# A change to a kernel

A Trainium2 kernel in Tile. Each change is traced through the code before it is run; then its result is given, and at the end why.

## The inputs

From the reference program:

~~~python
D_MODEL = 1024
BATCH = 1
SEQ = 512
DEPTH = 2
N_MIXERS = 2
N_A = (DEPTH + 1) // 2
N_B = DEPTH // 2
M_HEADS = 8
M_QK_DIM = 64
M_V_DIM = D_MODEL // M_HEADS
M_CHUNK = 64
M_F_BIAS_LO = 3.0
M_F_BIAS_HI = 6.0
M_IN_WIDTH = 2 * M_HEADS * M_QK_DIM + 2 * D_MODEL + 4 * M_HEADS
DILATED_GROUPS = ((128, 1), (512, 4), (2048, 16))
N_GROUPS = len(DILATED_GROUPS)
A_HEADS = 8
A_HEAD_DIM = D_MODEL // A_HEADS
A_IN_WIDTH = N_GROUPS * 3 * A_HEADS * A_HEAD_DIM
ROPE_DIM = A_HEAD_DIM // 4
ROPE_THETA = 500000.0
NEG_INF = -1e30
FFN_HIDDEN = -(-(8 * D_MODEL) // (3 * 256)) * 256
PLE_DIM = 256
EPS = 1e-6
kernel_name = "hybrid_mlstm_dilated_attn_encoder"
_first_inputs = setup_inputs
_narrow_inputs = setup_inputs
~~~

The reference program's inputs, by name, type and shape:

~~~text
x: float32 [1, 512, 1024]
p: float32 [2, 1, 512, 256]
positions: int32 [1, 512]
norm_mix: float32 [2, 1024]
a_w_in: float32 [1, 1024, 3104]
a_gate_bias: float32 [1, 32]
a_head_norm: float32 [1, 8, 128]
a_w_out: float32 [1, 1024, 1024]
b_w_in: float32 [1, 1024, 9216]
b_w_out: float32 [1, 1024, 1024]
norm_ffn: float32 [2, 1024]
w_gate: float32 [2, 1024, 2816]
w_up: float32 [2, 1024, 2816]
w_down: float32 [2, 2816, 1024]
norm_ple: float32 [2, 1024]
ple_gate: float32 [2, 1024, 1024]
ple_proj: float32 [2, 256, 1024]
final_norm: float32 [1024]
~~~

## The kernel

This version passes the check below.

~~~python
import math
from contextlib import ExitStack
import numpy as np
import concourse.bass as bass
import concourse.tile as tile
from concourse import mybir
from concourse._compat import with_exitstack
from concourse.masks import make_identity
F32 = mybir.dt.float32
F32R = mybir.dt.float32r
I32 = mybir.dt.int32
AF = mybir.ActivationFunctionType
ALU = mybir.AluOpType
AX = mybir.AxisListType
PSUM = bass.MemoryType.PSUM
DRAM = bass.MemoryType.DRAM
S, D, P = 512, 1024, 128
KT = D // P
NH = 8
FF = 2816
JT = FF // P
EPS = 1e-6
NEG = -1e30
WST = 3
@with_exitstack
def encoder_kernel(
    ctx: ExitStack,
    tc: tile.TileContext,
    x: bass.AP,
    p: bass.AP,
    positions: bass.AP,
    norm_mix: bass.AP,
    a_w_in: bass.AP,
    a_gate_bias: bass.AP,
    a_head_norm: bass.AP,
    a_w_out: bass.AP,
    b_w_in: bass.AP,
    b_w_out: bass.AP,
    norm_ffn: bass.AP,
    w_gate: bass.AP,
    w_up: bass.AP,
    w_down: bass.AP,
    norm_ple: bass.AP,
    ple_gate: bass.AP,
    ple_proj: bass.AP,
    final_norm: bass.AP,
    out: bass.AP,
    stop: str = "",
    dbg=None,
):
    nc = tc.nc
    V, A, G, T = nc.vector, nc.scalar, nc.gpsimd, nc.tensor
    cst = ctx.enter_context(tc.tile_pool(name="cst", bufs=1))
    up = ctx.enter_context(tc.tile_pool(name="up", bufs=1))
    wp = ctx.enter_context(tc.tile_pool(name="wp", bufs=1))
    sm = ctx.enter_context(tc.tile_pool(name="sm", bufs=1))
    pp = ctx.enter_context(tc.tile_pool(name="pp", bufs=1, space=PSUM))
    dr = ctx.enter_context(tc.tile_pool(name="dr", bufs=1, space=DRAM))
    cnt = [0]
    def nm(s):
        cnt[0] += 1
        return f"{s}_{cnt[0]}"
    def ut(shape=(P, S), dt=F32, tag="u", bufs=62):
        return up.tile(list(shape), dt, tag=tag, name=nm(tag), bufs=bufs)
    def small(shape, tag, bufs=2, dt=F32):
        return sm.tile(list(shape), dt, tag=tag, name=nm(tag), bufs=bufs)
    def ps(tag="pj", shape=(P, S), bufs=3):
        return pp.tile(list(shape), F32, tag=tag, name=nm(tag), bufs=bufs)
    def f(t):
        return t.bitcast(F32)
    def a_tile(t, i):
        return t[:, i * P:(i + 1) * P]
    def b_tile(t, r):
        return t[:, r::4]
    def tok_b(t):
        return t.rearrange("p (u r) -> p r u", r=4)
    def b_ord(t):
        return t.rearrange("p (r u) -> p r u", r=4)
    def wload(src, r0, nk, c0, ncol=256):
        stg = wp.tile([P, KT, 256], F32, tag="wst", name=nm("wst"), bufs=WST)
        nc.sync.dma_start(
            stg[:, :nk, :ncol],
            src[r0:r0 + nk * P, c0:c0 + ncol].rearrange("(k p) c -> p k c", p=P))
        return stg
    def wsplit(src, shape, eng=V):
        hi = wp.tile(list(shape), F32R, tag="wh", name=nm("wh"), bufs=3)
        lo = wp.tile(list(shape), F32R, tag="wl", name=nm("wl"), bufs=3)
        A.copy(hi, src)
        eng.tensor_tensor(lo, src, f(hi), op=ALU.subtract)
        return hi, lo
    def wcols(stg, nk, c, eng=V):
        return wsplit(stg[:, :nk, c * P:(c + 1) * P], (P, nk, P), eng)
    def mm3(o, ah, al, bh, bl, start, stop_):
        T.matmul(o, ah, bh, start=start, stop=False)
        T.matmul(o, ah, bl, start=False, stop=False)
        T.matmul(o, al, bh, start=False, stop=stop_)
    ident = cst.tile([P, P], F32, name="ident")
    make_identity(nc, ident)
    ones = cst.tile([P, 1], F32, name="ones")
    V.memset(ones, 1.0)
    warm = small((P, 1), "warm", 1)
    A.copy(warm, ones)
    hT = [cst.tile([P, S], F32, name=f"hT{k}") for k in range(KT)]
    NW_MIX, NW_FFN, NW_PLE, NW_HEAD = 0, 16, 32, 48
    nrow, nrow2 = ut((16, P)), ut((40, P))
    nw = cst.tile([P, 56], F32, name="nw")
    def norm_cols(rows, c0):
        t = ps("s", (P, rows.shape[0]), 3)
        T.transpose(t, rows, ident[:rows.shape[0], :rows.shape[0]])
        V.tensor_copy(nw[:, c0:c0 + rows.shape[0]], t)
    xt = [[None] * 2 for _ in range(4)]
    for hf in range(2):
        for i in range(4):
            if 4 * hf + i == 2:
                nc.sync.dma_start(nrow, norm_mix.rearrange("l (k p) -> (l k) p", p=P))
            t = ut()
            nc.sync.dma_start(t, x[0, i * P:(i + 1) * P, hf * 512:(hf + 1) * 512])
            xt[i][hf] = t
    for idx, src in enumerate((norm_ffn, norm_ple)):
        nc.sync.dma_start(nrow2[16 * idx:16 * idx + 16, :], src.rearrange("l (k p) -> (l k) p", p=P))
    nc.sync.dma_start(nrow2[32:40, :], a_head_norm.rearrange("l k p -> (l k) p"))
    norm_cols(nrow, 0)
    class Norm:
        def __init__(self, wcol):
            self.wcol = wcol
            self.xh, self.xl = [], []
            self.q = None
            self.rcol = None
        def add(self, k, square=True):
            h = hT[k]
            w = nw[:, self.wcol + k:self.wcol + k + 1]
            hi, lo = ut(dt=F32R), ut(dt=F32R)
            A.activation(hi, h, AF.Copy, scale=w)
            V.scalar_tensor_tensor(lo, h, w, f(hi), op0=ALU.mult, op1=ALU.subtract)
            self.xh.append(hi)
            self.xl.append(lo)
            if square:
                self.square(k)
        def square(self, k):
            s = ut()
            A.activation(s, hT[k], AF.Square)
            if self.q is None:
                self.q = s
            else:
                (G if k < KT - 1 else V).tensor_tensor(self.q, self.q, s, op=ALU.add)
        def stats(self, btiles=False):
            sp = ps("s", (P, 8), 3)
            for i in range(4):
                T.matmul(sp[:, i:i + 1], a_tile(self.q, i), ones, start=True, stop=True)
                if btiles:
                    T.matmul(sp[:, 4 + i:5 + i], b_tile(self.q, i), ones, start=True, stop=True)
            self.rcol = rsqrt_cols(sp[:, :8 if btiles else 4], 8 if btiles else 4, 1.0 / D)
        def bcast(self, by_pe=False):
            if by_pe:
                bp = ps("s", (P, S), 3)
                for i in range(4):
                    T.matmul(bp[:, i * P:(i + 1) * P], self.rcol[:, i:i + 1].to_broadcast([P, P]), ident,
                             start=True, stop=True)
                self.rB = ut()
                V.tensor_copy(self.rB, bp)
                return
            d = dr.tile([S], F32, tag="rbd", name=nm("rbd"), bufs=2)
            nc.sync.dma_start(d.rearrange("(i p) -> p i", p=P), self.rcol[:, 0:4])
            self.rB = ut()
            nc.sync.dma_start(self.rB, d.partition_broadcast(P))
        def ra(self, i):
            return self.rcol[:, i:i + 1]
        def rb(self, r):
            return self.rcol[:, 4 + r:5 + r]
    nhalf = cst.tile([P, 8], F32, name="nhalf")
    G.memset(nhalf, -0.5)
    def rsqrt_cols(src, n, scale):
        ms = small((P, n), f"ms{n}")
        V.tensor_scalar(ms, src, scale, EPS, op0=ALU.mult, op1=ALU.add)
        r = small((P, n), f"rs{n}")
        t = small((P, n), f"rt{n}")
        G.tensor_tensor(r, ms, nhalf[:, :n], op=ALU.pow)
        G.tensor_tensor(t, r, r, op=ALU.mult)
        G.tensor_tensor(t, t, ms, op=ALU.mult)
        G.tensor_scalar(t, t, -0.5, 1.5, op0=ALU.mult, op1=ALU.add)
        G.tensor_tensor(r, r, t, op=ALU.mult)
        return r
    ssx = small((P, 2, 4), "ssx", 1)
    for hf in range(2):
        for i in range(4):
            t = ut()
            A.activation(t, xt[i][hf], AF.Square, accum_out=ssx[:, hf, i:i + 1])
    def done(tiles):
        for k, t in enumerate(tiles):
            nc.sync.dma_start(dbg[k * P:(k + 1) * P, :], t)
    NROW = 40
    keep = ut((NROW, S))
    G.memset(keep, 1.0)
    G.memset(keep[0:8].rearrange("p (i t) -> p i t", i=4)[:, :, 0:1], 0.0)
    G.memset(keep[32:40].rearrange("p (i t) -> p i t", i=4)[:, :, 127:128], 0.0)
    m = ut((NROW, S))
    c = ut((NROW, S))
    G.memset(m, 0.0)
    G.memset(c, 0.0)
    gs = cst.tile([NROW, 3, 4], F32, name="gs")
    G.memset(gs, 0.0)
    bm = ut()
    G.memset(bm, 0.0)
    n = Norm(NW_MIX)
    for k in range(KT):
        tp = ps("s", (P, S), 3)
        for r in range(4):
            T.transpose(tp[:, r * P:(r + 1) * P],
                        xt[r][k // 4][:, (k % 4) * P:(k % 4 + 1) * P], ident)
        V.tensor_copy(hT[k], tp)
        n.add(k, False)
        if k == 3:
            V.tensor_tensor(ssx[:, 0], ssx[:, 0], ssx[:, 1], op=ALU.add)
            n.rcol = rsqrt_cols(ssx[:, 0], 4, 1.0 / D)
    a_in = a_w_in[0]
    gsm = small((P, KT, 4, 8), "gsm", 1)
    nc.scalar.dma_start(gsm.rearrange("p k b c -> p k (b c)"),
                        a_in[:, 3072:3104].rearrange("(k p) c -> p k c", p=P))
    gst = wp.tile([P, KT, 256], F32, tag="wst", name="gst", bufs=WST)
    G.memset(gst[:, :, :P], 0.0)
    G.tensor_copy(gst[:, :, :P].rearrange("p k (b c) -> p k b c", b=4)[:, :, :, 0:8], gsm)
    gbias = cst.tile([NROW, 2], F32, name="gbias")
    G.memset(gbias, 0.0)
    for e in range(4):
        g0 = 32 * (e % 2)
        nc.scalar.dma_start(gbias[g0:g0 + 8, e // 2:e // 2 + 1],
                            a_gate_bias[:, 8 * e:8 * e + 8].rearrange("a e -> e a"))
    gh, gl = wcols(gst, KT, 0)
    gp = ps()
    for k in range(KT):
        mm3(gp, gh[:, k], gl[:, k], n.xh[k], n.xl[k], k == 0, k == KT - 1)
    n.bcast(by_pe=True)
    ig = ut((NROW, S))
    zf = ut((NROW, S))
    V.tensor_tensor(ig, gp[0:NROW], n.rB[0:NROW], op=ALU.mult)
    V.tensor_tensor(zf, gp[64:64 + NROW], n.rB[64:64 + NROW], op=ALU.mult)
    V.tensor_scalar(ig, ig, gbias[:, 0:1], None, op0=ALU.add)
    lf = ut((NROW, S))
    A.activation(lf, zf, AF.Abs, bias=gbias[:, 1:2])
    A.activation(lf, lf, AF.Exp, scale=-1.0)
    A.activation(lf, lf, AF.Ln, bias=1.0)
    V.tensor_scalar(zf, zf, gbias[:, 1:2], 0.0, op0=ALU.add, op1=ALU.min)
    V.tensor_tensor(lf, zf, lf, op=ALU.subtract)
    V.tensor_tensor_scan(c[0:8], keep[0:8], lf[0:8], 0.0, ALU.mult, ALU.add)
    V.tensor_tensor_scan(c[32:40, ::-1], keep[32:40, ::-1], lf[32:40, ::-1], 0.0, ALU.mult, ALU.add)
    V.tensor_tensor_scan(m[0:8], lf[0:8], ig[0:8], 0.0, ALU.add, ALU.max)
    V.tensor_tensor_scan(m[32:40, ::-1], lf[32:40, ::-1], ig[32:40, ::-1], 0.0, ALU.add, ALU.max)
    arow = ut((NROW, S))
    V.tensor_tensor(arow, c, m, op=ALU.subtract)
    ad = dr.tile([16, S], F32, name="ad")
    nc.sync.dma_start(ad[0:8], arow[0:8])
    nc.sync.dma_start(ad[8:16], arow[32:40])
    V.tensor_tensor(bm[0:NROW], ig, c, op=ALU.subtract)
    A.activation(bm[64:64 + NROW], m, AF.Exp, scale=-1.0)
    c4 = c.rearrange("p (i t) -> p i t", i=4)
    V.tensor_copy(gs[0:8, 0, :], c4[0:8, :, 127])
    V.tensor_copy(gs[32:40, 0, :], c4[32:40, :, 0])
    V.tensor_tensor(gs[0:8, 1, 0:3], gs[0:8, 0, 0:3], gs[0:8, 0, 1:4], op=ALU.add)
    V.tensor_tensor(gs[0:8, 2, 0:2], gs[0:8, 1, 0:2], gs[0:8, 0, 2:4], op=ALU.add)
    V.tensor_tensor(gs[32:40, 1, 1:4], gs[32:40, 0, 1:4], gs[32:40, 0, 0:3], op=ALU.add)
    V.tensor_tensor(gs[32:40, 2, 2:4], gs[32:40, 1, 2:4], gs[32:40, 0, 0:2], op=ALU.add)
    gx = ut((NROW, 12, NROW))
    V.tensor_tensor(gx, ident[:NROW, :NROW].unsqueeze(1).to_broadcast([NROW, 12, NROW]),
                    gs.rearrange("p d i -> p (d i)").unsqueeze(2).to_broadcast([NROW, 12, NROW]), op=ALU.mult)
    bcol = cst.tile([P, 5, 4, NROW], F32, name="bcol")
    amask = cst.tile([P, 2, P], F32, name="amask")
    G.memset(amask, 0.0)
    for d, sg in ((0, 1), (1, -1)):
        G.affine_select(out=amask[:, d, :], in_=amask[:, d, :], pattern=[[sg, P]], compare_op=ALU.is_ge,
                        fill=NEG, base=0, channel_multiplier=-sg)
    def rowload(src, c0, eng=V):
        stg = wload(src, 0, KT, c0)
        return [wsplit(stg[:, 4 * e:4 * e + 4, :], (P, 4, 256), eng) for e in range(2)]
    def rowproj(src, c0, xsl, evict, halves=None):
        halves = halves or rowload(src, c0)
        for i in range(4):
            o = ps("pj", (P, 256), 3)
            for k in range(KT):
                wh, wl = halves[k // 4]
                mm3(o, xsl(n.xh[k], i), xsl(n.xl[k], i), wh[:, k % 4], wl[:, k % 4], k == 0, k == KT - 1)
            evict(o, i)
    def pair_proj(pr):
        stg = wp.tile([P, KT, 256], F32, tag="wst", name=nm("wst"), bufs=WST)
        for e in range(2):
            nc.sync.dma_start(stg[:, :, e * P:(e + 1) * P],
                              a_in[:, 512 * e + P * pr:512 * e + P * pr + P].rearrange("(k p) c -> p k c", p=P))
        qk = []
        for e in range(2):
            wh, wl = wcols(stg, KT, e, V if pr else G)
            o = ps()
            for k in range(KT):
                mm3(o, wh[:, k], wl[:, k], n.xh[k], n.xl[k], k == 0, k == KT - 1)
            t = ut()
            V.tensor_tensor(t, o, n.rB, op=ALU.mult)
            for hh in range(2):
                own, oth = (slice(64 * g, 64 * g + 64) for g in (hh, 1 - hh))
                if e == 0:
                    hi, lo = ut(dt=F32R), ut(dt=F32R)
                    A.activation(hi[own], t[own], AF.Copy, scale=0.125)
                    A.activation(hi[oth], t[own], AF.Copy, scale=0.125)
                    V.scalar_tensor_tensor(lo[own], t[own], 0.125, f(hi[own]), op0=ALU.mult, op1=ALU.subtract)
                    V.scalar_tensor_tensor(lo[oth], t[own], 0.125, f(hi[own]), op0=ALU.mult, op1=ALU.subtract)
                    qk.append((hi, lo))
                else:
                    st = ut(dt=F32R)
                    A.copy(st[own], t[own])
                    V.tensor_tensor(st[oth], t[own], f(st[own]), op=ALU.subtract)
                    qk.append(st)
        vt = [ut((P, 2, P + 1)) for _ in range(4)]
        for i in range(4):
            G.memset(vt[i][:, :, P:P + 1], 1.0)
        rowproj(a_in, D + 256 * pr, a_tile, lambda o, i: A.activation(
            vt[i][:, :, 0:P], o.rearrange("p (h d) -> p h d", h=2), AF.Copy, scale=n.ra(i)),
            rowload(a_in, D + 256 * pr, V if pr else G))
        return qk, vt
    def gate_proj(pr):
        og = [ut((P, 2, 256)) for _ in range(2)]
        def o_evict(o, i):
            t = og[i // 2][:, i % 2]
            A.activation(t, o, AF.Sigmoid, scale=n.ra(i))
        rowproj(a_in, 2 * D + 256 * pr, a_tile, o_evict)
        return og
    late = {}
    def bcast_rows(h):
        rows = []
        for d in range(2):
            ab = ut()
            nc.sync.dma_start(ab, ad[8 * d + h].partition_broadcast(P))
            rows.append(ab.rearrange("p (i q) -> p i q", i=4))
        return rows
    mh, ml = [], []
    def mlstm_pair(pr, qk, vt):
        hs = [ut() for _ in range(2)]
        ssq = small((P, 2, 4), "ssq", 4)
        def weigh(hh):
            h = 2 * pr + hh
            rows = bcast_rows(h)
            (qh, ql), k = qk[hh], qk[2 + hh]
            pt = [[None] * 4, [None] * 4]
            for s in range(4):
                sp = ps("s", (P, S), 3)
                T.matmul(sp, k[:, s * P:(s + 1) * P], qh, start=True, stop=False)
                T.matmul(sp, k[:, s * P:(s + 1) * P], ql, start=False, stop=True)
                for d in range(2):
                    w = ut()
                    w4 = w.rearrange("p (i q) -> p i q", i=4)
                    e = 32 * d + h
                    late["pool"] = G.tensor_tensor(w4[:, s], rows[d][:, s], amask[:, d, :], op=ALU.add)
                    n_ = 3 - s if d == 0 else s
                    if n_:
                        js = slice(s + 1, 4) if d == 0 else slice(0, s)
                        g = bcol[:, 1:1 + n_, s, e] if d == 0 else bcol[:, n_:0:-1, s, e]
                        G.tensor_tensor(w4[:, js], rows[d][:, js], g.unsqueeze(2).to_broadcast([P, n_, P]), op=ALU.add)
                    lo, hi = (s * P, S) if d == 0 else (0, (s + 1) * P)
                    A.activation(w[:, lo:hi], w[:, lo:hi], AF.Exp, bias=bcol[:, 0, s, e:e + 1])
                    V.tensor_tensor(w[:, lo:hi], w[:, lo:hi], sp[:, lo:hi], op=ALU.mult)
                    pt[d][s] = w
            return pt
        def values_of(hh, pt):
            h = 2 * pr + hh
            for j in range(4):
                o = ps("o", (P, 2, P + 1), 2)
                for d in range(2):
                    ks = list(range(0, j + 1)) if d == 0 else list(range(j, 4))
                    for s in ks:
                        T.matmul(o[:, d, :], pt[d][s][:, j * P:(j + 1) * P], vt[s][:, hh, :],
                                 start=s == ks[0], stop=s == ks[-1])
                den = small((P, 2), "den", 4)
                V.scalar_tensor_tensor(den, o[:, :, P], -1.0, bcol[:, 4, j, h::32], op0=ALU.mult, op1=ALU.max)
                V.tensor_tensor(den, o[:, :, P], den, op=ALU.max)
                V.reciprocal(den, den)
                dst = hs[hh][:, j * P:(j + 1) * P]
                A.activation(dst, o[:, 0, 0:P], AF.Copy, scale=den[:, 0:1])
                V.scalar_tensor_tensor(dst, o[:, 1, 0:P], den[:, 1:2], dst, op0=ALU.mult, op1=ALU.add)
                sq = small((P, P), "sq", 2)
                A.activation(sq, dst, AF.Square, accum_out=ssq[:, hh, j:j + 1])
        pts = [weigh(0), weigh(1)]
        for hh in range(2):
            values_of(hh, pts[hh])
        return hs, ssq
    def finish_pair(pr, hs, ssq, og):
        rn = rsqrt_cols(ssq.rearrange("p h i -> p (h i)"), 8, 1.0 / P)
        for hh in range(2):
            h = 2 * pr + hh
            tp = ps("s", (P, S), 3)
            for j in range(4):
                dst = hs[hh][:, j * P:(j + 1) * P]
                V.scalar_tensor_tensor(dst, dst, rn[:, 4 * hh + j:4 * hh + j + 1],
                                       og[j // 2][:, j % 2, hh * P:hh * P + P], op0=ALU.mult, op1=ALU.mult)
                T.transpose(a_tile(tp, j), dst, ident)
            w = nw[:, NW_HEAD + h:NW_HEAD + h + 1]
            hi, lo = ut(dt=F32R), ut(dt=F32R)
            A.activation(hi, tp, AF.Copy, scale=w)
            V.scalar_tensor_tensor(lo, tp, w, f(hi), op0=ALU.mult, op1=ALU.subtract)
            mh.append(hi)
            ml.append(lo)
    first = pair_proj(0)
    norm_cols(nrow2, 16)
    bp = ps("s", (P, 4, P), 3)
    for i in range(4):
        T.transpose(bp[:, i, :], bm[:, i * P:(i + 1) * P], ident)
    A.copy(bcol[:, 0], bp[:, :, 0:NROW])
    A.copy(bcol[:, 4], bp[:, :, 64:64 + NROW])
    gb = ps("s", (P, 3, 4 * NROW), 3)
    T.matmul(gb.rearrange("p d e -> p (d e)"), ones[:NROW].to_broadcast([NROW, P]),
             gx.rearrange("p a b -> p (a b)"), start=True, stop=True)
    V.tensor_copy(bcol[:, 1:4].rearrange("p d i e -> p (d i e)"), gb.rearrange("p d e -> p (d e)"))
    cells = [mlstm_pair(pr, *(pair_proj(pr) if pr else first)) for pr in range(4)]
    ogs = [gate_proj(0)]
    for pr in range(4):
        if pr < 3:
            ogs.append(gate_proj(pr + 1))
        finish_pair(pr, *cells[pr], ogs[pr])
    def colproj(src, xh, xl, nk, evict, ncols):
        for c2 in range(ncols // 256):
            o = [ps(), ps()]
            for k0 in range(0, nk, KT):
                kn = min(KT, nk - k0)
                st = wload(src, k0 * P, kn, 256 * c2)
                for cc in range(2):
                    wh, wl = wcols(st, kn, cc)
                    for k in range(kn):
                        mm3(o[cc], wh[:, k], wl[:, k], xh[k0 + k], xl[k0 + k],
                            k0 + k == 0, k0 + k == nk - 1)
                    if k0 + kn == nk:
                        evict(o[cc], 2 * c2 + cc)
    def residual(nxt):
        def ev(o, k):
            V.tensor_tensor(hT[k], o, hT[k], op=ALU.add)
            nxt.add(k)
        return ev
    nf = Norm(NW_FFN)
    colproj(a_w_out[0], mh, ml, KT, residual(nf), D)
    if stop == "mix0":
        return done(hT)
    nf.stats()
    nf.bcast()
    def ffn(l, n, nxt, rows=True):
        ah, al = [], []
        for j2 in range(JT // 2):
            sg = wload(w_gate[l], 0, KT, 256 * j2)
            su = wload(w_up[l], 0, KT, 256 * j2)
            for cc in range(2):
                og_ = ps()
                wh, wl = wcols(sg, KT, cc)
                for k in range(KT):
                    mm3(og_, wh[:, k], wl[:, k], n.xh[k], n.xl[k], k == 0, k == KT - 1)
                gt = ut()
                V.tensor_tensor(gt, og_, n.rB, op=ALU.mult)
                A.activation(gt, gt, AF.Silu)
                ou = ps("o", (P, S), 2)
                wh, wl = wcols(su, KT, cc)
                for k in range(KT):
                    mm3(ou, wh[:, k], wl[:, k], n.xh[k], n.xl[k], k == 0, k == KT - 1)
                u = ut()
                V.tensor_tensor(u, ou, n.rB, op=ALU.mult)
                V.tensor_tensor(u, u, gt, op=ALU.mult)
                hi, lo = ut(dt=F32R), ut(dt=F32R)
                A.copy(hi, u)
                V.tensor_tensor(lo, u, f(hi), op=ALU.subtract)
                ah.append(hi)
                al.append(lo)
        pt = ple_in(l)
        colproj(w_down[l], ah, al, JT, residual(nxt), D)
        if rows:
            nxt.stats()
            nxt.bcast()
        return pt
    def ple_in(l):
        rows = []
        for r in range(4):
            t = ut((P, 256))
            nc.sync.dma_start(t, p[l, 0, r * P:(r + 1) * P, :])
            rows.append(t)
        ph, pl = [], []
        for k in range(2):
            tp = ps("s", (P, S), 3)
            for r in range(4):
                T.transpose(tp[:, r * P:(r + 1) * P], rows[r][:, k * P:(k + 1) * P], ident)
            hi, lo = ut(dt=F32R), ut(dt=F32R)
            A.copy(hi, tp)
            V.tensor_tensor(lo, tp, f(hi), op=ALU.subtract)
            ph.append(hi)
            pl.append(lo)
        return ph, pl
    def ple(l, n, nxt, pt):
        ph, pl = pt
        pend = {}
        def ev(o, k):
            t = ut()
            V.tensor_tensor(t, o, n.rB, op=ALU.mult)
            A.activation(t, t, AF.Sigmoid)
            c2, cc = k // 2, k % 2
            if cc == 0:
                pend["w"] = wload(ple_proj[l], 0, 2, 256 * c2)
            wh, wl = wcols(pend["w"], 2, cc)
            o2 = ps("s", (P, S), 3)
            for kk in range(2):
                mm3(o2, wh[:, kk], wl[:, kk], ph[kk], pl[kk], kk == 0, kk == 1)
            V.tensor_tensor(t, t, o2, op=ALU.mult)
            V.tensor_tensor(hT[k], t, hT[k], op=ALU.add)
            nxt.add(k)
        colproj(ple_gate[l], n.xh, n.xl, KT, ev, D)
        nxt.stats(btiles=True)
        nxt.bcast()
    with tc.issue_after(late["pool"].ins):
        ROPE = 32
        inv = (500000.0 ** (-np.arange(0, ROPE, 2, dtype=np.float64) / ROPE)).astype(np.float32)
        frow = small((1, 32), "frow", 1)
        for e in range(16):
            G.memset(frow[:, e::16], float(inv[e]))
        fps = ps("s", (32, 1), 3)
        T.matmul(fps, frow, ones[0:1, :], start=True, stop=True)
        fcol = small((32, 1), "fcol", 1)
        V.tensor_copy(fcol, fps)
        pi = ut((32, S), I32)
        nc.gpsimd.dma_start(pi, positions[0].partition_broadcast(32))
        ang = ut((32, S))
        V.tensor_copy(ang, pi)
        V.tensor_scalar(ang, ang, fcol, None, op0=ALU.mult)
        MAGIC = 1.5 * 2.0 ** 23
        C1 = 6.28125
        C2 = float(np.float32(np.round((2 * math.pi - C1) * 2 ** 21) / 2 ** 21))
        C3 = float(np.float32(2 * math.pi - C1 - C2))
        sgn = cst.tile([32, 1], F32, name="sgn")
        G.memset(sgn, 1.0)
        G.memset(sgn[0:16], -1.0)
        def trig(t, shift):
            kq = ut((32, S))
            V.tensor_scalar(kq, ang, 1.0 / (2 * math.pi), shift / (2 * math.pi), op0=ALU.mult, op1=ALU.add)
            V.tensor_scalar(kq, kq, MAGIC, None, op0=ALU.add)
            V.tensor_scalar(kq, kq, -MAGIC, None, op0=ALU.add)
            V.scalar_tensor_tensor(t, kq, -C1, ang, op0=ALU.mult, op1=ALU.add)
            V.scalar_tensor_tensor(t, kq, -C2, t, op0=ALU.mult, op1=ALU.add)
            V.scalar_tensor_tensor(t, kq, -C3, t, op0=ALU.mult, op1=ALU.add)
            if shift:
                V.tensor_scalar(t, t, shift, None, op0=ALU.add)
            lim = 3.1415925
            V.tensor_scalar(t, t, lim, -lim, op0=ALU.min, op1=ALU.max)
            A.activation(t, t, AF.Sin)
        RS = cst.tile([32, S], F32, name="RS")
        RC = cst.tile([P, S], F32, name="RC")
        trig(RS, 0.0)
        trig(RC[0:32], math.pi / 2)
        gA = cst.tile([P, 3, 2, P], F32, name="gA")
        G.memset(gA, 0.0)
        for e in range(3):
            blk = gA[:, e, 0]
            G.affine_select(out=blk, in_=blk, pattern=[[1, P]], compare_op=ALU.is_ge,
                            fill=NEG, base=64, channel_multiplier=-1)
            G.affine_select(out=blk, in_=blk, pattern=[[-1, P]], compare_op=ALU.is_ge,
                            fill=NEG, base=64, channel_multiplier=1)
            lf_, rt_ = gA[:, e, 1, 64:P], gA[:, e, 1, 0:64]
            if e == 0:
                G.memset(lf_, NEG)
            else:
                G.affine_select(out=lf_, in_=lf_, pattern=[[1, 64]], compare_op=ALU.is_ge,
                                fill=NEG, base=0, channel_multiplier=-1)
            if e == 2:
                G.memset(rt_, NEG)
            else:
                G.affine_select(out=rt_, in_=rt_, pattern=[[-1, 64]], compare_op=ALU.is_ge,
                                fill=NEG, base=64 - P, channel_multiplier=1)
        gB = cst.tile([P, 2, P], F32, name="gB")
        G.tensor_copy(gB[:, 0], gA[:, 0, 0])
        cls = small((4, P), "cls", 1)
        G.memset(cls, 1.0)
        G.affine_select(out=cls, in_=cls, pattern=[[0, 32], [1, 4]], compare_op=ALU.is_equal,
                        fill=0.0, base=0, channel_multiplier=-1)
        cps = ps("s", (P, P), 3)
        T.matmul(cps, cls, cls, start=True, stop=True)
        V.tensor_scalar(gB[:, 1], cps, -NEG, NEG, op0=ALU.mult, op1=ALU.add)
    def swap(src, nq, to_b):
        d = dr.tile([S, nq], F32, tag=f"swd{nq}", name=nm("swd"), bufs=3)
        va = d.rearrange("(i p) q -> p i q", p=P)
        vb = d.rearrange("(u r) q -> u r q", r=4)
        o = small((P, 4, nq), f"swo{nq}", 3)
        nc.sync.dma_start(va if to_b else vb, src)
        nc.sync.dma_start(o, vb if to_b else va)
        return o
    npl = Norm(NW_PLE)
    pt = ffn(0, nf, npl)
    if stop == "ffn0":
        return done(hT)
    n1 = Norm(NW_MIX + 8)
    ple(0, npl, n1, pt)
    if stop == "ple0":
        return done(hT)
    n = n1
    rB = n.rB
    V.scalar_tensor_tensor(RS, RS, sgn, rB[0:32], op0=ALU.mult, op1=ALU.mult)
    V.tensor_tensor(RC[0:32], RC[0:32], rB[0:32], op=ALU.mult)
    A.copy(RC[32:64], rB[32:64])
    A.copy(RC[64:P], rB[64:P])
    b_in = b_w_in[0]
    SC = P ** -0.5
    def col(g, s, h):
        return ((g * 3 + s) * NH + h) * P
    def rope_evict(o, dst, b_layout):
        view = tok_b if b_layout else (lambda t: t)
        V.tensor_tensor(dst, view(o), view(RC), op=ALU.mult)
        sh = ut((32, S))
        V.stream_shuffle(sh, o[0:32], [(e + 16) % 32 for e in range(32)])
        G.tensor_tensor(sh, sh, RS, op=ALU.mult)
        G.tensor_tensor(dst[0:32], dst[0:32], view(sh), op=ALU.add)
    def values(pr):
        vs = []
        for g in range(3):
            t = [ut((P, 2, 256)) for _ in range(2)]
            scl = n.ra if g == 0 else n.rb
            rowproj(b_in, col(g, 2, 2 * pr), a_tile if g == 0 else b_tile, lambda o, i: A.activation(
                t[i // 2][:, i % 2], o, AF.Copy, scale=scl(i)))
            vs.append([t[i // 2][:, i % 2] for i in range(4)])
        t = [ut((P, 2, 256)) for _ in range(2)]
        side = [t[i // 2][:, i % 2] for i in range(4)]
        for i in range(4):
            if i < 3:
                G.tensor_copy(side[i][0:64], vs[0][i + 1][0:64])
            else:
                G.memset(side[i][0:64], 0.0)
            if i > 0:
                G.tensor_copy(side[i][64:P], vs[0][i - 1][64:P])
            else:
                G.memset(side[i][64:P], 0.0)
        vs.append(side)
        return vs
    def qk_head(h):
        res = {}
        for g in range(3):
            for s in range(2):
                c0 = col(g, s, h)
                stg = wp.tile([P, KT, 256], F32, tag="wst", name=nm("wst"), bufs=WST)
                nc.sync.dma_start(stg[:, :, :P], b_in[:, c0:c0 + P].rearrange("(k p) c -> p k c", p=P))
                wh, wl = wcols(stg, KT, 0)
                o = ps("o", (P, S), 2) if h == 0 and g + s == 1 else ps()
                for k in range(KT):
                    mm3(o, wh[:, k], wl[:, k], n.xh[k], n.xl[k], k == 0, k == KT - 1)
                if g == 0 and s == 1:
                    t = ut()
                    rope_evict(o, t, False)
                    t4 = t.rearrange("p (i t) -> p i t", i=4)
                    kh, kl = ([ut((P, 2, 256), F32R) for _ in range(2)] for _ in range(2))
                    for b, i0, ni, c0, w, i1, c1 in ((0, 0, 2, 0, P, 0, 0), (1, 0, 2, 0, P, 2, 0),
                                                     (0, 0, 2, P, 64, 1, 0), (1, 0, 1, P, 64, 3, 0),
                                                     (0, 1, 1, 192, 64, 0, 64), (1, 0, 2, 192, 64, 1, 64)):
                        d = (slice(None), slice(i0, i0 + ni), slice(c0, c0 + w))
                        z = t4[:, i1:i1 + ni, c1:c1 + w]
                        A.copy(kh[b][d], z)
                        G.tensor_tensor(kl[b][d], z, f(kh[b][d]), op=ALU.subtract)
                    for kk in (kh, kl):
                        G.memset(f(kk[1])[:, 1, P:192], 0.0)
                        G.memset(f(kk[0])[:, 0, 192:256], 0.0)
                    t = (kh, kl)
                elif g == 0:
                    t = ut()
                    rope_evict(o, t, False)
                    hi, lo = ut(dt=F32R), ut(dt=F32R)
                    A.copy(hi, t)
                    V.tensor_tensor(lo, t, f(hi), op=ALU.subtract)
                    t = (hi, lo)
                else:
                    t = ut()
                    rope_evict(o, b_ord(t), True)
                res[g, s] = t
        return res
    def scores(qk):
        pA = [ut((P, 2, 256)) for _ in range(2)]
        pB = [ut((P, 2, 256)) for _ in range(2)]
        mx = small((P, 2, 4), "mx", 2)
        st = small((P, 4, 2), "st", 2)
        dB = small((P, 4), "dB", 2)
        ng = small((P, 2, 4), "ng", 2)
        (qh, ql), (kh, kl) = qk[0, 0], qk[0, 1]
        for i in range(4):
            o = ps("s", (P, 256), 3)
            mm3(o, a_tile(qh, i), a_tile(ql, i), kh[i // 2][:, i % 2], kl[i // 2][:, i % 2], True, True)
            e = 0 if i == 0 else (2 if i == 3 else 1)
            V.tensor_tensor_reduce(pA[i // 2][:, i % 2], o, gA[:, e].rearrange("p s t -> p (s t)"),
                                   1.0, -3e38, ALU.add, ALU.max, mx[:, 0, i:i + 1])
        for r in range(4):
            o = ps("s", (P, 256), 3)
            for g in (1, 2):
                T.matmul(o[:, (g - 1) * P:g * P], qk[g, 0][:, r * P:(r + 1) * P],
                         qk[g, 1][:, r * P:(r + 1) * P], start=True, stop=True)
            V.tensor_tensor_reduce(pB[r // 2][:, r % 2], o, gB.rearrange("p s q -> p (s q)"),
                                   1.0, -3e38, ALU.add, ALU.max, mx[:, 1, r:r + 1])
        V.tensor_scalar(ng, mx, -SC, None, op0=ALU.mult)
        V.tensor_copy(st[:, :, 0], ng[:, 0])
        for i in range(4):
            A.activation(pA[i // 2][:, i % 2], pA[i // 2][:, i % 2], AF.Exp, bias=ng[:, 0, i:i + 1],
                         scale=SC, accum_out=st[:, i, 1:2])
            A.activation(pB[i // 2][:, i % 2], pB[i // 2][:, i % 2], AF.Exp, bias=ng[:, 1, i:i + 1],
                         scale=SC, accum_out=dB[:, i:i + 1])
        so = swap(st, 2, True)
        e2 = small((P, 2, 4), "e2", 2)
        mn = small((P, 4), "mn", 2)
        V.tensor_tensor(mn, so[:, :, 0], ng[:, 1], op=ALU.min)
        V.tensor_tensor(e2[:, 0], so[:, :, 0], mn, op=ALU.subtract)
        V.tensor_tensor(e2[:, 1], ng[:, 1], mn, op=ALU.subtract)
        A.activation(e2, e2, AF.Exp, scale=-1.0)
        dn = small((P, 2, 4), "dn", 2)
        V.tensor_tensor(dn[:, 0], e2[:, 0], so[:, :, 1], op=ALU.mult)
        V.tensor_tensor(dn[:, 1], e2[:, 1], dB, op=ALU.mult)
        V.tensor_tensor(dn[:, 0], dn[:, 0], dn[:, 1], op=ALU.add)
        V.reciprocal(dn[:, 0], dn[:, 0])
        V.tensor_tensor(e2, e2, dn[:, 0:1].to_broadcast([P, 2, 4]), op=ALU.mult)
        sa = swap(e2[:, 0].unsqueeze(2), 1, False)
        aA = sa[:, :, 0]
        for b in range(2):
            V.tensor_tensor(pA[b], pA[b], aA[:, 2 * b:2 * b + 2].unsqueeze(2).to_broadcast([P, 2, 256]),
                            op=ALU.mult)
            V.tensor_tensor(pB[b], pB[b], e2[:, 1, 2 * b:2 * b + 2].unsqueeze(2).to_broadcast([P, 2, 256]),
                            op=ALU.mult)
        return pA, pB
    def attend(pr, probs, vs):
        o = [ps("o", (P, S), 2) for _ in range(2)]
        def turned(e, bi):
            src, sel = probs[e][bi // 2], bi % 2
            tp = ps("s", (P, S), 3)
            for i in range(4):
                T.transpose(tp[:, i * P:(i + 1) * P], src[i // 2][:, i % 2, sel * P:(sel + 1) * P], ident)
            pt = ut()
            if bi % 2:
                V.tensor_copy(pt, tp)
            else:
                A.copy(pt, tp)
            return pt
        def product(e, bi, pt):
            vv = vs[(0, 3, 1, 2)[bi]]
            for i in range(4):
                T.matmul(a_tile(o[e], i) if bi < 2 else b_tile(o[e], i), vv[i][:, e * P:(e + 1) * P],
                         pt[:, i * P:(i + 1) * P], start=bi == 0 and i == 0, stop=bi == 3 and i == 3,
                         skip_group_check=True)
        todo = []
        for bi in range(4):
            for e in range(2):
                todo.append((e, bi, turned(e, bi)))
                if len(todo) > 3:
                    product(*todo.pop(0))
        for t in todo:
            product(*t)
        for e in range(2):
            hi, lo = ut(dt=F32R), ut(dt=F32R)
            A.copy(hi, o[e])
            V.tensor_tensor(lo, o[e], f(hi), op=ALU.subtract)
            mh.append(hi)
            ml.append(lo)
    mh, ml = [], []
    for pr in range(NH // 2):
        qks = [qk_head(2 * pr + e) for e in range(2)]
        pr_ = [scores(qk) for qk in qks]
        vs = values(pr)
        attend(pr, pr_, vs)
    nf = Norm(NW_FFN + 8)
    colproj(b_w_out[0], mh, ml, KT, residual(nf), D)
    if stop == "mix1":
        return done(hT)
    nf.stats()
    nf.bcast()
    npl = Norm(NW_PLE + 8)
    pt = ffn(1, nf, npl, rows=False)
    if stop == "ffn1":
        return done(hT)
    n = npl
    ph, pl = pt
    fnb = []
    for hf in range(2):
        t = ut()
        nc.sync.dma_start(t, final_norm[hf * 512:(hf + 1) * 512].partition_broadcast(P))
        fnb.append(t)
    def rows_load(src, r0, nk, hf):
        stg = wp.tile([P, 4, 512], F32, tag="wst", name=nm("wst"), bufs=WST)
        nc.sync.dma_start(stg[:, :nk], src[r0:r0 + nk * P, hf * 512:(hf + 1) * 512].rearrange("(k p) c -> p k c", p=P))
        return stg[:, :nk]
    def pair_split(src):
        hi, lo = wsplit(src, (P, 2, 512))
        return [(hi[:, k], lo[:, k]) for k in range(2)]
    def tile_split(src, nk):
        parts = []
        for k in range(nk):
            hi, lo = ut(dt=F32R), ut(dt=F32R)
            A.copy(hi, src[:, k])
            V.tensor_tensor(lo, src[:, k], f(hi), op=ALU.subtract)
            parts.append((hi, lo))
        return parts
    pw = [pair_split(rows_load(ple_proj[1], 0, 2, 0))]
    st = [rows_load(ple_gate[1], 512 * e, 4, 0) for e in range(2)]
    gw = [pair_split(st[0][:, 0:2]) + pair_split(st[0][:, 2:4]) + tile_split(st[1], 4)]
    ss = small((P, 4, 3), "ss", 1)
    mss = small((P, 4), "mslast", 1)
    hs = [[] for _ in range(4)]
    for hf in range(2):
        for i in range(4):
            ms, hh = mss[:, i:i + 1], hs[i]
            parts = 2 if hf == 1 and i == 3 else 1
            w = 512 // parts
            o2 = ps("s", (P, S), 3)
            for k in range(2):
                mm3(o2, a_tile(ph[k], i), a_tile(pl[k], i), *pw[hf][k], k == 0, k == 1)
            tp = ps("o", (P, S), 2)
            o = [ps("pj", (P, w), 3) for _ in range(parts)]
            t, sq = ut(), ut()
            def turn():
                for k in range(4):
                    T.transpose(tp[:, k * P:(k + 1) * P], a_tile(hT[4 * hf + k], i), ident)
            if parts == 2:
                turn()
            for c in range(parts):
                for k in range(KT):
                    if k == KT - 1 and parts == 1:
                        turn()
                    wh, wl = gw[hf][k]
                    cs = slice(w * c, w * c + w)
                    mm3(o[c], a_tile(n.xh[k], i), a_tile(n.xl[k], i), wh[:, cs], wl[:, cs], k == 0, k == KT - 1)
            if n.rcol is None:
                n.stats()
            for c in range(parts):
                cs = slice(w * c, w * c + w)
                A.activation(t[:, cs], o[c], AF.Sigmoid, scale=n.ra(i))
                V.tensor_tensor(t[:, cs], t[:, cs], o2[:, cs], op=ALU.mult)
                V.tensor_tensor(t[:, cs], t[:, cs], tp[:, cs], op=ALU.add)
                e = hf + c
                A.activation(sq[:, cs], t[:, cs], AF.Square, accum_out=ss[:, i, e:e + 1])
                V.tensor_scalar(ms, ss[:, i, e:e + 1], ms if e else D * EPS, None, op0=ALU.add)
            V.tensor_tensor(t, t, fnb[hf], op=ALU.mult)
            hh.append(t)
            if hf == 0:
                if i == 0:
                    pw.append(tile_split(rows_load(ple_proj[1], 0, 2, 1), 2))
                    gw.append([])
                    for e in range(2):
                        gw[1] += tile_split(rows_load(ple_gate[1], 512 * e, 4, 1), 4)
                continue
            r, nt = small((P, 1), "rlast", 2), small((P, 1), "ntlast", 2)
            G.tensor_tensor(r, ms, nhalf[:, 0:1], op=ALU.pow)
            V.tensor_scalar(nt, r, r, ms, op0=ALU.mult, op1=ALU.mult)
            V.tensor_scalar(nt, nt, -0.5 * 32, 1.5 * 32, op0=ALU.mult, op1=ALU.add)
            V.tensor_tensor(r, r, nt, op=ALU.mult)
            for e in range(2):
                if e:
                    V.tensor_scalar(hh[e], hh[e], r, None, op0=ALU.mult)
                else:
                    A.activation(hh[e], hh[e], AF.Copy, scale=r)
                nc.sync.dma_start(out[0, i * P:(i + 1) * P, e * 512:(e + 1) * 512], hh[e])
_INS = ['x', 'p', 'positions', 'norm_mix', 'a_w_in', 'a_gate_bias', 'a_head_norm', 'a_w_out', 'b_w_in',
        'b_w_out', 'norm_ffn', 'w_gate', 'w_up', 'w_down', 'norm_ple', 'ple_gate', 'ple_proj', 'final_norm']
_OUTS = [((1, 512, 1024), 'float32')]
def kernel(**inputs):
    import numpy as _np
    import concourse.bacc as _bacc
    import concourse.tile as _tile
    from concourse import mybir as _mybir
    from concourse.bass_utils import run_bass_kernel_spmd as _run
    nc = _bacc.Bacc("TRN2", target_bir_lowering=False, num_devices=1)
    arrays, args = {}, []
    for name in _INS:
        a = _np.ascontiguousarray(inputs[name])
        arrays[f"in_{name}_dram"] = a
        args.append(nc.dram_tensor(f"in_{name}_dram", a.shape, _mybir.dt.from_np(a.dtype), kind="ExternalInput").ap())
    for i, (shape, dtype) in enumerate(_OUTS):
        dt = _mybir.dt.from_np(_np.dtype(dtype))
        args.append(nc.dram_tensor(f"out_{i}_dram", shape, dt, kind="ExternalOutput").ap())
    with _tile.TileContext(nc) as tc:
        encoder_kernel(tc, *args)
    r = _run(nc, [arrays], core_ids=[0])
    got = tuple(r.results[0][f"out_{i}_dram"] for i in range(len(_OUTS)))
    return got[0]
~~~

## The check

Each version is built for the chip and then run in the instruction-level simulator with its race detector on. The run must end, and the outputs must be finite and agree with the reference within bounds. A version can fail by a data race, a semaphore race, a deadlock, NaN or inf, wrong values, a read of memory that it has not written, or a refusal by the build. The simulator fills memory that was never written with NaN and refuses most reads of bytes that still belong to an earlier tile. Tile gives a tile its slot at its first write; tiles of one tag take their slots in the order in which the code first writes them, while other ready work may be reordered; a deadlock over slots is found when the kernel is built.

## Change 1, to the kernel above

~~~diff
--- before.py
+++ after.py
@@ -60,7 +60,7 @@
     def nm(s):
         cnt[0] += 1
         return f"{s}_{cnt[0]}"
-    def ut(shape=(P, S), dt=F32, tag="u", bufs=62):
+    def ut(shape=(P, S), dt=F32, tag="u", bufs=50):
         return up.tile(list(shape), dt, tag=tag, name=nm(tag), bufs=bufs)
     def small(shape, tag, bufs=2, dt=F32):
         return sm.tile(list(shape), dt, tag=tag, name=nm(tag), bufs=bufs)
~~~

### Trace

1. The diff has one hunk. The default `bufs` of `ut` goes from 62 to 50, so tag "u" has 50 slots instead of 62. It touches every `ut(...)` call. No shape, index, PSUM tag, DMA or engine operand changes.

2. Space. The largest "u" tile has 512 fp32 per partition, or 2048 bytes (`(P, S)`, `(P, 2, 256)`). The pool goes from 126976 to 102400 bytes, so SBUF use shrinks and no space refusal can come from this line.

3. What can fail is the count of tiles alive together. A slot is freed only once every accessor of its tile is done, and first writes follow code order. The question for each phase is whether more than 50 tiles must be alive.

4. Setup and `pair_proj(0)`. `xt` holds 8 tiles, `nrow` and `nrow2` 2, `keep`, `m`, `c`, `bm` 4, and `n.xh`/`n.xl` grow to 16. That is 30 plus a few temporaries. After the transposes the 8 `xt` slots return, while `ig`, `zf`, `lf`, `arow`, `gx` and `rB` come and go. The sum stays under 50.

5. mLSTM, pair 3, end of `weigh(1)`. Held are `n.xh`/`n.xl` 16 (still needed by `gate_proj`), earlier `hs` 6, `qk` of the second head 3, `vt` 4, weights `w` 16 and `rows` 2. The total is 47. At pair 2 it is 16 + rB 1 + 4 + 3 + 4 + 16 + 2 = 46. During `values_of` the rows are free and `hs` adds up to 2, so it fits.

6. `gate_proj` and `finish_pair`. At pair 2, xh/xl 16 (at most), `hs` 4, `og` about 4, `mh`/`ml` up to 12: near 36. At `colproj(a_w_out[0], ...)` it is `mh`/`ml` 16, `nf.xh`/`nf.xl` 16, `q` and a square: 34. These close by count.

7. `ffn(0, nf, npl)`. On entry the live tiles are `n.xh` 8, `n.xl` 8 and `n.rB` 1, so 17. Each of the 22 trips (`JT // 2` = 11, times two `cc`) writes `gt`, `u`, `hi`, `lo` and appends `hi`, `lo` to `ah`, `al`. Their only readers stand in `colproj(w_down[l], ah, al, JT, ...)`, after the loop.
   - Trip 0: 17 + gt + u = 19; then u, hi, lo = 20; it leaves 19.
   - Trip 15: it enters with 17 + 30 = 47. gt, u make 49; with gt freed, u, hi, lo make 50. Exactly full; it leaves 49.
   - Trip 16: it enters with 17 + 32 = 49. `V.tensor_tensor(gt, og_, n.rB, ...)` takes slot 50. `V.tensor_tensor(u, ou, n.rB, ...)` needs a 51st.

8. Can any slot return before `u` of trip 16 is written? `gt` is last read by `V.tensor_tensor(u, u, gt, ...)`, which follows that first write of `u`. `n.rB` is read by that write itself and by trips 17 to 21. `n.xh`/`n.xl` are read by matmuls through trip 21.

9. Could reordering run those later matmuls ahead? Their `og_` outputs use tag "pj" with 3 slots, and `ou` uses tag "o" with 2. Trip 17's `ou` could take the second "o" slot, but trip 18's needs trip 16's `ou` evicted, which is the blocked `u` write. Trip 21 cannot be reached, so the 16 operand tiles stay held.

10. Could the 32 `ah`/`al` tiles free early through `w_down`? Every column group `c2` of 0 to 3 reads all of them, and the accumulation of `c2` = 0 must reach k = 21, whose `ah[21]` is not yet written. The later groups need the PSUM pairs returned. None of the 32 can be freed.

11. Does the model agree with 62? At trip 20: 17 + 40 = 57, with u, hi, lo 60. At trip 21, 59 + gt + u = 61 at the very most. Both are within 62, so the passing constant fits this count and 50 does not.

12. Later places, briefly. At pair 3, attention holds `n1` operands 16, `mh`/`ml` 12, and two `qk_head` results 20: 48. `pA` makes at most 50, and the first head's g = 0 tiles return 6 slots before `pB` is written. That is tight but possible. `ffn(1, ...)` repeats the shortage of step 7.

13. Weighing. The first `ffn` requires 51 live "u" tiles at trip 16 against 50 slots, with no schedule that frees one. The cycle is `u` waiting for a slot, and every holder waiting on work behind `u`. It lies in slot allocation, so the build should find it before any run. No race or stale read comes earlier, since a reused slot still waits for its release. The forecast is a deadlock.

Verdict before the run: it deadlocks (chance of passing: 2 in 100).

### Result

The version deadlocked.

~~~text
DeadlockException: Deadlock detected!
Tile u_731_4249 (needed by I-4250, InstTensorTensor from kernel.py::456) is waiting for a slot of tag 'u' of pool 'up' (bufs=50); all of that tag's slots are held by u_484_2684, u_485_2685, u_489_2719, u_490_2720, u_497_2759, u_498_2760, u_502_2795, u_503_2796, u_510_2835, u_511_2836, u_515_2871, u_516_2872, u_523_2911, u_524_2912, u_528_2947, u_529_2948, u_536_2970, u_556_3132, u_557_3133, u_566_3200, u_567_3201, u_578_3272, u_579_3273, u_588_3340, u_589_3341, u_600_3412, u_601_3413, u_610_3480, u_611_3481, u_622_3552, u_623_3553, u_632_3620, u_633_3621, u_644_3692, u_645_3693, u_654_3760, u_ [cut]
Tile o_750_4360 (needed by I-4365, InstMatmult from kernel.py::94) is waiting for a slot of tag 'o' of pool 'pp' (bufs=2); all of that tag's slots are held by o_728_4220, o_738_4288.
Tile wst_805_4690 (needed by I-4691, InstDMACopy from kernel.py::81) is waiting for a slot of tag 'wst' of pool 'wp' (bufs=3); all of that tag's slots are held by wst_766_4464, wst_767_4466, wst_800_4632.
Tile wh_773_4501 (needed by I-4503, InstTensorCopy from kernel.py::88) is waiting for a slot of tag 'wh' of pool 'wp' (bufs=3); all of that tag's slots are held by wh_751_4361, wh_761_4429, wh_769_4469.
Tile pj_768_4468 (needed by I-4473, InstMatmult from kernel.py::94) is waiting for a slot of tag 'pj' of pool 'pp' (bufs=3); all of that tag's slots are held by pj_734_4256, pj_746_4328, pj_756_4396.
If the tiles on a line above must be live at the same time, raise bufs= for their tag or give some of them another tag.
  line 863, in kernel: with _tile.TileContext(nc) as tc:
~~~

## Trying a fix

Step 7 found this: `u_731_4249`, needed by I-4250, is `u` of trip 16, the 51st tile against `bufs=50`; the holder list is cut. `ah`/`al` need earlier draining. The closing loop's `i == 0` preload overfills likewise: 22 + 8 + 1 + 20 = 51.

~~~diff
--- before.py
+++ after.py
@@ -461,6 +461,10 @@
                 ah.append(hi)
                 al.append(lo)
+            if j2 == KT // 2 - 1:
+                colproj(w_down[l, 0:KT * P, :], ah, al, KT,
+                        lambda o, k: V.tensor_tensor(hT[k], o, hT[k], op=ALU.add), D)
+                ah, al = [], []
         pt = ple_in(l)
-        colproj(w_down[l], ah, al, JT, residual(nxt), D)
+        colproj(w_down[l, KT * P:FF, :], ah, al, JT - KT, residual(nxt), D)
         if rows:
             nxt.stats()
@@ -826,5 +830,5 @@
             hh.append(t)
             if hf == 0:
-                if i == 0:
+                if i == 3:
                     pw.append(tile_split(rows_load(ple_proj[1], 0, 2, 1), 2))
                     gw.append([])
~~~

Draining eight hidden tiles into `hT` leaves at most 28 `ah`/`al` tiles: the last trip peaks near 17 + 26 + 3 = 46. The later preload waits until `gw[0]` is spent, so the end peaks at 47. Attention pair 3 reaches at most 50 and is the main risk. The split sum changes only fp32 rounding, and the pool keeps 50 slots. A pass is likely. Chance of passing: 87 in 100.

The patched version passed the check.

The run confirms that 50 slots suffice with both hunks, attention pair 3 included; it was not run on a chip. The patch cures the fault and keeps `bufs=50`, giving up the early preload and one uninterrupted `w_down` accumulation. "overfills likewise" is unproven: 51 is a code-order count, the matmuls for `i` = 1 to 3 need no "u" slot and could free `gw[0]`, and no run tested that hunk alone.

## Why change 1 failed

Tiles that must be live together need that many slots of their tag, as the message's own advice says. Every `hi` and `lo` kept in `ah` and `al` counts until its last reader, the down projection, has run. Before the change `bufs=62` protected the loop: it covers even the count of 59 + `u` + `hi` + `lo` = 62 at trip 21, with no operand tile taken off. With too low a number the kept tiles can be consumed sooner or take slots of another tag.

On a chip. The build stops while the instructions are being ordered, so no program exists and nothing reaches a chip.

The trace in hindsight. The forecast was right. Steps 7 and 8 decided it, and step 9's blocked "o" chain is printed in the message.

Step 7 is inexact in saying that the only readers of `hi` and `lo` stand in `colproj`: `V.tensor_tensor(lo, u, f(hi), op=ALU.subtract)` reads `hi` inside the trip. The last readers do stand in `colproj`, so its counts hold.

Step 11's 61 is an upper bound. Trip 21's `u` reads a finished `ou`, so the 16 operand tiles have had their last reader by then. Its conclusion that 62 suffices for the loop holds. The trace never counts the unsplit down projection: in code order `nxt.add(5)` stands at 44 `ah`/`al`, 4 `ph`/`pl`, 12 new operands, `q` and a square, which is 62. That is a code-order count.

Step 12 called the attention phase "tight but possible" at 50, and the pass of the patched version bears that out. Its remark on `ffn(1, ...)` concerns the unsplit loop; the patched version splits both calls, so that shortage was never run by itself.

To carry over. When a change lowers `bufs` of a shared tag, find the loop that appends tiles whose last read comes after it, and count trip by trip the operands, kept results and temporaries against the new number, taking off tiles whose last reader must already be done.
